# A change to a kernel

A Trainium2 kernel in Tile. Each change is traced through the code before it is run; then its result is given, and at the end why.

## The inputs

From the reference program:

~~~python
D_MODEL = 1024
BATCH = 1
SEQ = 1024
DEPTH = 2
A_HEADS = 8
A_HEAD_DIM = 64
A_WIDTH = A_HEADS * A_HEAD_DIM
A_KV_RANK = 128
IDX_HEADS = 8
IDX_DIM = 64
TOPK_MAX = 256
Q_BLOCK = 128
POOL_WINDOWS = (2, 4, 8, 16)
POOL_WIDTH = D_MODEL - A_WIDTH
POOL_GROUP = POOL_WIDTH // len(POOL_WINDOWS)
EVEN_SPLITS = (A_WIDTH, A_WIDTH + A_KV_RANK, A_WIDTH + A_KV_RANK + IDX_HEADS * IDX_DIM, A_WIDTH + A_KV_RANK + IDX_HEADS * IDX_DIM + IDX_DIM, A_WIDTH + A_KV_RANK + IDX_HEADS * IDX_DIM + IDX_DIM + IDX_HEADS)
EVEN_IN = EVEN_SPLITS[-1] + POOL_WIDTH
C_HEADS = 8
C_HEAD_DIM = 128
C_WIDTH = C_HEADS * C_HEAD_DIM
CONV_WIDTH = 4
CHUNK = 64
ODD_SPLITS = (3 * C_WIDTH, 4 * C_WIDTH, 4 * C_WIDTH + C_HEADS)
ODD_IN = 4 * C_WIDTH + 2 * C_HEADS
D_FF = 4 * D_MODEL
N_EVEN = (DEPTH + 1) // 2
N_ODD = DEPTH // 2
ROPE_THETA = 10000.0
NORM_EPS = 1e-6
NEG_SCORE = -1e30
kernel_name = 'hybrid_dsa_pool_gdn_trunk'
~~~

The reference program's inputs, by name, type and shape:

~~~text
x: float32 [1, 1024, 1024]
mix_norm: float32 [2, 1024]
mlp_norm: float32 [2, 1024]
w_ff1: float32 [2, 1024, 4096]
w_ff2: float32 [2, 4096, 1024]
ev_w_in: float32 [1, 1024, 1736]
ev_kv_norm: float32 [1, 128]
ev_w_uk: float32 [1, 128, 64]
ev_w_uv: float32 [1, 128, 64]
ev_pool_w: float32 [1, 4, 128, 128]
ev_pool_scale: float32 [1, 512]
ev_w_out: float32 [1, 1024, 1024]
od_w_in: float32 [1, 1024, 4112]
od_conv_w: float32 [1, 4, 3072]
od_a_log: float32 [1, 8]
od_dt_bias: float32 [1, 8]
od_o_norm: float32 [1, 128]
od_w_out: float32 [1, 1024, 1024]
final_norm: float32 [1024]
~~~

## The kernel

This version passes the check below. Parts that the changes do not touch are left out, as marked.

~~~python
from collections import deque
from contextlib import ExitStack, nullcontext
from itertools import chain
import numpy as np
import concourse.bass as bass
import concourse.tile as tile
from concourse import mybir
from concourse._compat import with_exitstack
F32 = mybir.dt.float32
F32R = mybir.dt.float32r
BF16 = mybir.dt.bfloat16
I32 = mybir.dt.int32
U32 = mybir.dt.uint32
U16 = mybir.dt.uint16
AF = mybir.ActivationFunctionType
OP = mybir.AluOpType
P = 128
D = 1024
L = 1024
HL = 512
KT = D // P
NH = 8
EPS = 1e-6
NEG = -1e30
FF = 4096
T_COLS, T_ROWS = 5.6, 1.4
TOPK = 256
LEVELS = (2, 4, 8, 16, 32, 64)
STAGGER = 8
FILL = (5.6, 4.7)
BANKS = {"even": {"g": 2, "o": 1, "t": 5}, "odd": {"g": 2, "o": 1, "d": 2, "t": 3}}
C_ID, C_ONE = 0, P
C_ALL = P + 2
C_SWAP, C_CAUS = 0, P
C_WSEL = 3 * P
C_CNT = C_WSEL + 8
C_EVEN = C_CNT + 64
C_TRI, C_DM, C_LM, C_M1, C_I32, C_LV = 0, P, 2 * P, 3 * P, 3 * P + 32, 3 * P + 64
C_ODD = C_LV + 16 * 4
R_MIX = 0
R_MLP = 16
R_FIN = 32
R_PSC = 40
R_KVN = 44
R_ON = 45
R_CONV = 46
R_ALOG = R_CONV + 96
R_DT = R_ALOG + 8
R_N = R_DT + 8
def const_tables():
    i = np.arange(P)
    a, b = i[:, None], i[None, :]
    c = np.zeros((P, C_ALL), np.float32)
    c[:, C_ID:C_ID + P] = a == b
    c[:, C_ONE:C_ONE + 2] = 1.0
    e = np.zeros((P, C_EVEN), np.float32)
    e[:, C_SWAP:C_SWAP + P] = a == (b ^ 32)
    e[:, C_CAUS + P:C_CAUS + 2 * P] = np.where(b <= a, 0.0, NEG)
    for h in range(8):
        e[64 + h, C_WSEL + h] = 1.0
    for g, w in enumerate((2, 4, 8, 16)):
        e[:, C_CNT + 16 * g:C_CNT + 16 * (g + 1)] = 1.0 / np.minimum(np.arange(16) + 1, w).astype(np.float32)
    o = np.zeros((P, C_ODD), np.float32)
# ... lines 64 to 68 left out
    o[:, C_I32:C_I32 + 32] = at == cols
    for n, lv in enumerate(LEVELS[:4]):
        odd = cols[(cols // lv) % 2 == 1][None, :]
        o[:, C_LV + 16 * n:C_LV + 16 * (n + 1)] = (at // (2 * lv) == odd // (2 * lv)) & ((at // lv) % 2 == 0)
    r = np.arange(40)[:, None]
    sel = (r % 32 == np.arange(8)[None, :]).astype(np.float32)
    return {"ca": c, "ce": e, "co": o, "cs": sel}
def rope_table():
    inv = np.float32(10000.0) ** (-np.arange(0, 64, 2, dtype=np.float32) / np.float32(64))
    ang = np.arange(L, dtype=np.float32)[:, None] * inv[None, :].astype(np.float32)
    p = np.arange(P)
    cos = np.cos(ang).T[p % 32]
    sin = np.sin(ang).T[p % 32] * np.where((p % 64) < 32, -1.0, 1.0).astype(np.float32)[:, None]
    t = np.stack([cos, sin], axis=1).astype(np.float32)
    return np.ascontiguousarray(t.reshape(P, 2, 2, HL).transpose(2, 0, 1, 3).reshape(2, P, 2 * HL))
KEYS = ["ckv", "kiwi"] + [("qi", p) for p in range(4)]
EVEN_A = KEYS + [("u", 0), ("u", 1), ("u", 2), ("q", 0), ("u", 3), ("q", 1), ("q", 2), ("q", 3)]
EVEN_B = KEYS + [("u", p) for p in range(4)] + [("q", p) for p in range(4)]
HELD = 2
BESIDE = (4.0, 3.4, 2.2, 6.0)
class Ring:
    def __init__(self, pool, name, n, cols, usual=None):
        self.pool, self.name, self.n, self.cols, self.usual = pool, name, n, cols, usual or cols
        self.count = 0
    def get(self, dtype=F32, cols=None):
        c = cols or self.usual
        self.count += 1
        assert c * mybir.dt.size(dtype) <= 4 * self.cols
        return self.pool.tile([P, c], dtype, name=self.name, tag=self.name, bufs=self.n)
    def parts(self):
        return self.get(F32R)
class Trunk:
    def __init__(self, ctx, tc, I, out):
        self.tc, self.nc, self.I, self.out = tc, tc.nc, I, out
        nc = self.nc
        self.stack = ctx
        cp = self.pool("consts")
        self.sm = self.pool("small", 2)
        nc.scalar.preload_act_table_set("exp_and_others")
        self.ca = cp.tile([P, C_ALL], F32, name="ca")
        self.prm = cp.tile([P, R_N], F32, name="prm")
        self.ident, self.ones = self.ca[:, C_ID:C_ID + P], self.ca[:, C_ONE:C_ONE + 2]
        wp = self.pool("weights")
        self.W, self.WM, self.raw = Ring(wp, "w", 4, 512), Ring(wp, "wm", 4, 512), Ring(wp, "raw", 4, 512)
        mp = self.pool("common")
        self.X, self.Y, self.T = Ring(mp, "x", 8, 1024), Ring(mp, "y", 4, 1024), Ring(mp, "temps", 5, 528, 512)
        self.H = [Ring(mp, f"h{n}", 8, 512) for n in range(2)]
        self.act, self.acts, self.searching = self.Y, deque(maxlen=3), True
        self.background, self.masked, self.pace, self.solo = [], {0, 1}, 3, False
    def pool(self, name, bufs=1, stack=None, side=None):
        return (stack or self.stack).enter_context(
            self.tc.tile_pool(name=name, bufs=bufs, side=side, reuse_waits="tile"))
    def c(self, at, n=P):
        return self.cx[:, at:at + n]
    def banks(self, name, stack):
        self.n_banks = BANKS[name]
        self.ps = stack.enter_context(self.tc.tile_pool(name=f"psum {name}", bufs=1, space=bass.MemoryType.PSUM,
                                                        reuse_waits="tile"))
    def bank(self, tag="t"):
        tag = tag if tag in self.n_banks else "t"
        return self.ps.tile([P, 512], F32, name=f"ps_{tag}", tag=tag, bufs=self.n_banks[tag])
    def small(self, n, name, bufs=2):
        return self.sm.tile([P, n], F32, name=name, tag=name, bufs=bufs)
    def copy(self, out, in_):
        self.nc.scalar.activation(out, in_, AF.Copy)
    def rest(self, lo, full, hi, pool=True):
        eng = self.nc.gpsimd if pool else self.nc.vector
        eng.tensor_tensor(lo, full, hi.bitcast(F32), op=OP.subtract)
    def split(self, out, full, pool=True):
        self.copy(out[:, 0:512], full)
        self.rest(out[:, 512:1024], full, out[:, 0:512], pool)
    def plan(self, **streams):
        self.queue = {n: deque(t) for n, t in streams.items()}
        self.ready = {n: deque() for n in streams}
        self.rings, self.ahead, self.loaded = {}, {}, dict.fromkeys(streams, 0)
        for n in streams:
            self.room(n, self.WM if n == "m" else self.W)
    def room(self, st, *rings, ahead=None):
        self.rings[st] = rings
        self.ahead[st] = sum(r.n // 2 for r in set(rings)) - 1 if ahead is None else ahead
    def prefetch(self, st, n):
        nc = self.nc
        while self.queue[st] and len(self.ready[st]) < n:
            key, src, cols = self.queue[st].popleft()
            rings = self.rings[st]
            ring = rings[self.loaded[st] % len(rings)]
            self.loaded[st] += 1
            hi, lo = ring.get(F32R)[:, :cols], ring.get(F32R)[:, :cols]
            full = self.raw.get()[:, :cols]
            nc.sync.dma_start(full, src)
            self.copy(hi, full)
            self.rest(lo, full, hi)
            self.ready[st].append((key, hi, lo, ring))
    def chunk(self, key, st="a"):
        self.prefetch(st, 1)
        k, hi, lo, _ = self.ready[st].popleft()
        assert k == key, (k, key)
        self.prefetch(st, self.ahead[st])
        return hi, lo
    def columns(self, key, st="a", cols=P):
        for n in range(2):
            yield [t.rearrange("p (k c) -> p k c", k=KT // 2) for t in self.chunk((key, n), st)]
    def last_matmul(self):
        return next(i for i in reversed(self.nc.cur_bb.bb.instructions) if i.engine == mybir.EngineType.PE)
    def tick(self, n=1):
        for _ in range(n):
            for g in list(self.background):
                if self.step_background(g) is self:
                    self.background.remove(g)
    def step_background(self, g):
        with self.tc.high_priority(offset=50) if self.searching else nullcontext():
            return next(g, self)
    def drain(self):
        while self.background:
            self.tick()
    def mm3(self, ps, wh, wl, xh, xl, start, stop):
        mm = self.nc.tensor.matmul
        mm(ps, wh, xh, start=start, stop=False)
        mm(ps, wh, xl, start=False, stop=False)
        mm(ps, wl, xh, start=False, stop=stop)
    def project(self, key, x, cols=P, tag="g", st="a"):
        ps = self.bank(tag)
        for n, w in enumerate(self.columns(key, st, cols)):
            for j in range(KT // 2):
                k = n * KT // 2 + j
                self.mm3(ps[:cols], w[0][:, j], w[1][:, j], x[k][:, 0:512], x[k][:, 512:1024], k == 0, k == KT - 1)
        self.tick(self.pace)
        return ps
    def rsqrt(self, m, n, out=None):
        v = self.nc.vector
        y = self.small(n, "rs_y") if out is None else out
        t = self.small(n, "rs_t")
        v.tensor_scalar(t.bitcast(I32), m.bitcast(I32), 1, None, op0=OP.logical_shift_right)
        v.tensor_scalar(y.bitcast(I32), t.bitcast(I32), -1, 0x5F3759DF, op0=OP.mult, op1=OP.add)
        for _ in range(3):
            v.scalar_tensor_tensor(t, y, -0.5, y, op0=OP.mult, op1=OP.mult)
            v.tensor_tensor(t, t, m, op=OP.mult)
            v.scalar_tensor_tensor(y, t, 1.5, y, op0=OP.add, op1=OP.mult)
        return y
    def over_partitions(self, cols):
        ps = self.bank()
        for c in range(4):
            self.nc.tensor.transpose(ps[:, c * P:(c + 1) * P], cols[:, c:c + 1].to_broadcast([P, P]), self.ident)
        return ps
    def rstd(self, sq, n):
        return self.over_partitions(self.rstd_cols(sq, n))
    def rstd_cols(self, sq, n, out=None):
        nc = self.nc
        ps = self.bank()
        for c in range(4):
            nc.tensor.matmul(ps[:, 2 * c:2 * c + 2], sq[:, c * P:(c + 1) * P], self.ones[:, 0:2], start=True, stop=True)
        m = self.small(4, "rs_m")
        nc.vector.tensor_scalar(m, ps[:, :8].rearrange("p (c x) -> p c x", x=2)[:, :, 0], 1.0 / n, EPS,
                                op0=OP.mult, op1=OP.add)
        return self.rsqrt(m, 4, out)
    def norm_scale(self, h):
        return self.rstd(self.squares(h), D)
    def squares(self, h):
        acc = None
        for t in h:
            acc = self.add_square(acc, t)
        return acc
    def add_square(self, acc, t):
        sq = self.T.get()
        self.nc.scalar.activation(sq, t, AF.Square)
        if acc is None:
            return sq
        self.nc.vector.tensor_tensor(acc, acc, sq, op=OP.add)
        return acc
    def norm(self, h, gain, ring=None):
        return self.normed(h, gain, self.norm_scale(h), ring)
    def normed(self, h, gain, r, ring=None):
        x = []
        for k in range(KT):
            f = self.T.get()
            self.nc.vector.scalar_tensor_tensor(f, h[k], self.prm[:, gain + k:gain + k + 1], r, op0=OP.mult, op1=OP.mult)
            s = (ring or self.X).parts()
            self.split(s, f, k % 2 == 0)
            x.append(s)
        return x
    def rotate(self, p, ps2, s, p_in_psum=False):
        nc = self.nc
        cos, sin = self.ropes[s][:, 0:512], self.ropes[s][:, 512:1024]
        t1, r = self.T.get(), self.T.get()
        (nc.vector if p_in_psum else nc.gpsimd).tensor_tensor(t1, p, cos, op=OP.mult)
        nc.vector.tensor_tensor(r, ps2, sin, op=OP.mult)
        nc.vector.tensor_tensor(r, r, t1, op=OP.add)
        return r
    def key_stacks(self, r, ring):
        s = ring.parts()
        self.split(s, r, False)
        return s
    def query_stacks(self, p, s, ring):
        nc = self.nc
        r = self.rotate(*p, s)
        q = ring.parts()
        a, b = q[:, 0:512], q[:, 512:1024]
        self.copy(a[0:64], r[0:64])
        self.copy(b[64:128], r[64:128])
        eng = nc.vector if s else nc.gpsimd
        eng.tensor_tensor(a[64:128], r[0:64], a[0:64].bitcast(F32), op=OP.subtract)
        eng.tensor_tensor(b[0:64], r[64:128], b[64:128].bitcast(F32), op=OP.subtract)
        return q
    def scores(self, q, j, keys, n, i):
        out = []
        for c in range(i // 4 + 1):
            w = min(512, (i + 1) * P - c * 512)
            ps = self.bank()
            lhs = q[:, n * 512 + j * P:n * 512 + (j + 1) * P]
            for v in range(2):
                self.nc.tensor.matmul(ps[:, :w], lhs, keys[c][:, v * 512:v * 512 + w], start=v == 0, stop=v == 1)
            out.append((c * 512, w, ps))
        return out
    def gained(self, h, k, x):
        nc = self.nc
        f, gain = self.T.get(), self.prm[:, R_MIX + k:R_MIX + k + 1]
        nc.vector.tensor_scalar(f, h[k], gain, None, op0=OP.mult)
        t = self.X.parts()
        nc.scalar.activation(t[:, 0:512], h[k], AF.Copy, scale=gain)
        self.rest(t[:, 512:1024], f, t[:, 0:512], k % 2 == 0)
        x.append(t)
    def even_scales(self, acc):
        r = self.rstd_cols(acc, D, self.small(4, "even_r"))
        n8 = self.small(4, "even_n8")
        self.nc.vector.tensor_scalar(n8, r, -0.125, None, op0=OP.mult)
        r8 = self.small(4, "even_r8")
        self.nc.vector.tensor_scalar(r8, r, 0.125, None, op0=OP.mult)
        self.scales.append((r, n8, r8))
    def even_first(self):
        nc = self.nc
        nc.sync.dma_start(self.prm, self.I["prm"])
        h, x = [self.H[0].get() for _ in range(KT)], []
        self.h[0] = h
        load = lambda k: nc.sync.dma_start(h[k], self.I["xt"][k * P:(k + 1) * P, 0:HL])
        load(0)
        keys, ws = (("ckv", P), ("kiwi", 72)), [[], []]
        pss = [self.bank("g") for _ in keys]
        acc = self.T.get()
        for k in range(KT):
            if k < 4:
                self.prefetch("a", k + 1)
                t, n = self.ready["a"][k], k // 2
                ws[n].append([w.rearrange("p (k c) -> p k c", k=KT // 2) for w in t[1:3]])
            if k + 1 < KT:
                load(k + 1)
            if k == KT - 2:
                nc.sync.dma_start(self.ca, self.I["ca"])
                nc.sync.dma_start(self.cx, self.I["ce"])
            self.gained(h, k, x)
            sq = self.T.get() if k else acc
            nc.scalar.activation(sq, h[k], AF.Square)
            if k:
                nc.vector.tensor_tensor(acc, acc, sq, op=OP.add)
            for n in range(2):
                for kk in range(k + 1) if (n, k) == (1, 3) else () if n and k < 3 else (k,):
                    w, j = ws[n][kk // 4], kk % 4
                    self.mm3(pss[n][:keys[n][1]], w[0][:, j], w[1][:, j], x[kk][:, 0:512],
                             x[kk][:, 512:1024], kk == 0, kk == KT - 1)
        for key, _ in keys:
            for n in range(2):
                self.chunk((key, n))
        self.even_scales(acc)
        pss.append(self.project(EVEN_A[2], x, tag="t"))
        self.copy(self.rb, self.over_partitions(self.scales[0][0]))
        return x, pss
    def even_second(self):
        nc = self.nc
        hs = []
        for k in range(0, KT, 2):
            t = self.PB.get().rearrange("p (k t) -> p k t", k=2)
            nc.sync.dma_start(t, self.I["xt"][k * P:(k + 2) * P, HL:L].rearrange("(k p) t -> p k t", k=2))
            hs += [t[:, 0], t[:, 1]]
        self.even_scales(self.squares(hs))
        return hs
    def even_latent(self, s, ps):
        nc = self.nc
        sq, cf = self.T.get(), self.A.get()
        nc.vector.tensor_tensor(cf, ps, self.rb, op=OP.mult)
        nc.scalar.activation(sq, cf, AF.Square)
        yield
        rope = self.RO.get()
        nc.sync.dma_start(rope, self.I["rope"][s])
        self.ropes.append(rope)
        y = self.rstd_cols(sq, P)
        yield
        r = self.over_partitions(y)
        nc.vector.scalar_tensor_tensor(cf, cf, self.prm[:, R_KVN:R_KVN + 1], r, op0=OP.mult, op1=OP.mult)
        yield
        p1, p2 = self.bank(), self.bank()
        nc.tensor.matmul(p1, self.wkv[:, 0:128], cf, start=True, stop=True)
        nc.tensor.matmul(p2, self.wkv[:, 128:256], cf, start=True, stop=True)
        self.kst.append(self.key_stacks(self.rotate(p1, p2, s, True), self.KS))
        pv = self.bank()
        for j in range(4):
            nc.tensor.matmul(pv[:, j * 64:(j + 1) * 64], cf[:, j * P:(j + 1) * P], self.wkv[:, 256:320],
                             start=True, stop=True)
        va = self.VA.get()
        self.copy(va, pv[:, :256])
        self.vau.append(va)
    def even_index_keys(self, s, ps):
        nc = self.nc
        kw = self.A.get()
        nc.vector.tensor_tensor(kw[:72], ps[:72], self.rb[:72], op=OP.mult)
        yield
        p1, p2 = self.bank(), self.bank()
        for ps, w in ((p1, self.ident), (p2, self.c(C_SWAP))):
            for at in (0, 64):
# ... lines 376 to 385 left out
        self.wis.append(wi)
    def swapped(self, ps, raw=False):
        pc = ps
        if not raw:
            pc = self.A.get()
            self.copy(pc, ps)
        ps2 = self.A.get()
        for at in range(0, P, 32):
            self.nc.sync.dma_start(ps2[at:at + 32], pc[at ^ 32:(at ^ 32) + 32])
        return pc, ps2
    def even_index(self, s, p, ps):
        pc = self.swapped(ps)
        yield
        self.qis.append(self.query_stacks(pc, s, self.Y))
        if s == 0:
            yield
            for _ in self.index_scores(s, p):
                pass
    def index_scores(self, s, p):
# ... lines 405 to 430 left out
        if p == 3:
            self.drain()
            self.background.append(self.topk((4, 5, 6, 7), 2) if s else self.topk((2, 3), 1))
            self.pace = 0 if s else 3
    def even_kept(self, s, key, ps):
        raw = self.H[1].get()
        self.copy(raw, ps)
        self.kept.append((key, raw))
        yield
    def even_query(self, s, p, ps):
        pc = self.swapped(ps, s == 1)
        yield
        self.qs[s].append(self.query_stacks(pc, s, self.Q))
# ... lines 444 to 456 left out
        cur, st = u, 1
# ... lines 458 to 470 left out
        for _ in range(2):
# ... lines 472 to 474 left out
        py = self.bank()
        self.mm3(py, self.pw[0][:, g * P:(g + 1) * P], self.pw[1][:, g * P:(g + 1) * P],
                 pp[:, 0:512], pp[:, 512:1024], True, True)
        nc.scalar.activation(pl, py, AF.Copy, scale=self.prm[:, R_PSC + g:R_PSC + g + 1])
        self.yb[s].append(pl)
    def even_steps(self, s, x, keys, first=()):
        first = deque(first)
        late = {"ckv": self.even_latent, "kiwi": self.even_index_keys, "qi": self.even_index, "u": self.even_pool,
                "q": self.even_query}
        for key in keys:
            name, *n = [key] if isinstance(key, str) else key
            ps = first.popleft() if first else self.project(key, x, 72 if name == "kiwi" else P)
            g = self.even_kept(s, key, ps) if s and name in "uq" else late[name](s, *n, ps)
            next(g)
            self.step_late()
            self.late.append(g)
            yield
    def step_late(self):
        for g in list(self.late):
            if next(g, self) is self:
                self.late.remove(g)
    def topk(self, blocks, nv):
        nc = self.nc
        v = nc.vector
        G = len(blocks)
        small = lambda name: self.small(G, f"tk{G}_{name}", bufs=1)
# ... lines 501 to 506 left out
        col = lambda t, g: t[:, g:g + 1]
        def count(g, th, op, of=None):
            v.tensor_scalar(junk[:, :size[g]], sc[g] if of is None else of, th, 0.0, op0=op, op1=OP.add,
                            accum_out=col(cnt, g))
        def halves(g):
            return sc[g].bitcast(U16).rearrange("p (n two) -> p n two", two=2)
        def turn(g):
            v.tensor_scalar(sc[g], sc[g], col(sg, g), None, op0=OP.mult)
# ... lines 515 to 561 left out
        for g in range(G):
# ... lines 563 to 574 left out
            self.masked.add(blocks[g])
    def probs(self, i, par, q, ring, total):
        nc = self.nc
        nk = i + 1
# ... lines 579 to 593 left out
    def values(self, i, prs, out):
        nc = self.nc
        nk = i + 1
        for at in range(0, nk, 4):
# ... lines 598 to 608 left out
            for kb in range(n):
                va = self.vau[at // 4][:, kb * 64:(kb + 1) * 64]
                for par in range(2):
                    nc.tensor.matmul(out[par * 64:(par + 1) * 64], va, pts[par][:, kb * P:(kb + 1) * P],
                                     start=at + kb == 0, stop=at + kb == nk - 1)
    def attend(self, blocks, qs, ring, ya):
        nc = self.nc
        units = [(p, i) for p in range(4) for i in blocks]
        ready, at = deque(), {}
        for unit in units + [None]:
# ... lines 619 to 634 left out
            if unit is None or len(ready) > 1:
# ... lines 636 to 638 left out
                if n == 3:
# ... lines 640 to 646 left out
                    ya.append(y)
    def even_out(self, s, ya, yb, ring):
        nc = self.nc
        y = []
        for b in yb:
            t = ring.parts()
            self.split(t, b)
            y.append(t)
        yield
        y = ya + y
        for m in range(KT):
            if s == 0:
                h = self.h[0][m]
            else:
                h = self.h[1][m] = self.H[1].get()
                nc.sync.dma_start(h, self.I["xt"][m * P:(m + 1) * P, HL:L])
            ps = self.bank("g")
            for n, w in enumerate(self.columns(("eo", m))):
                for j in range(KT // 2):
                    k = (KT // 2 * n + j + KT // 2) % KT
                    self.mm3(ps, w[0][:, j], w[1][:, j], y[k][:, 0:512], y[k][:, 512:1024], n + j == 0,
                             n == 1 and j == KT // 2 - 1)
            nc.vector.tensor_tensor(h, ps, h, op=OP.add)
            yield
    def squared(self, ps):
        nc = self.nc
        r, y = self.T.get(), self.act.parts()
        self.acts.append(self.act)
        with self.tc.high_priority(offset=100):
            nc.scalar.activation(r, ps, AF.Relu)
            nc.scalar.activation(y[:, 0:512], r, AF.Square)
            nc.vector.scalar_tensor_tensor(ps, ps, 0.0, r, op0=OP.max, op1=OP.mult)
            self.rest(y[:, 512:1024], ps, y[:, 0:512], False)
        return y
    def accumulate(self, key, st, a, s, chunks=range(4)):
        nc = self.nc
        for c in chunks:
            w = [t.rearrange("p (n c) -> p n c", n=2) for t in self.chunk((key, c), st)]
            for m in (2 * c, 2 * c + 1):
                ps, cs = self.bank("t" if self.solo and m % 2 else "d"), slice(m % 2 * P, (m % 2 + 1) * P)
                for n in range(2):
                    self.mm3(ps, w[0][:, n, cs], w[1][:, n, cs], a[n][:, 0:512], a[n][:, 512:1024], n == 0, n == 1)
                h = self.h[s][m]
                nc.vector.tensor_tensor(h, ps, h, op=OP.add)
                yield T_ROWS
    def mlp_order(self):
        for g in range(FF // 256 + 1):
            for n in range(2):
                yield (g if g < FF // 256 else None), n, g - 1, (2 * n, 2 * n + 1)
    def mlp_half(self, l, s, x):
        a = {}
        for g, n, before, chunks in self.mlp_order():
            if g is not None:
                ps = self.project(("f1", l, 2 * g + n), x, st="m")
                if n == 0:
                    a[g] = [self.squared(ps)]
                self.pending = n == 1
                yield T_COLS
            if before >= 0:
                yield from self.accumulate(("f2", l, before), "m", a[before], s, chunks)
            if g is not None and n == 1:
                a[g].append(self.squared(ps))
                self.pending = False
    def mlp_units(self, l):
        out = []
        for g, n, before, chunks in self.mlp_order():
            if g is not None:
                out += [((("f1", l, 2 * g + n), c), self.I["w1"][l, 2 * g + n][:, c * 512:(c + 1) * 512], 512)
                        for c in range(2)]
            if before >= 0:
                out += [((("f2", l, before), c), self.I["w2"][l, before, c], 512) for c in chunks]
        return out
    def silu(self, y):
        t = self.T.get()
        self.nc.scalar.activation(t, y, AF.Tanh)
        self.nc.vector.scalar_tensor_tensor(y, t, 1.0, y, op0=OP.add, op1=OP.mult)
# ... lines 723 to 725 left out
        ps = self.bank("g")
# ... lines 727 to 765 left out
        ps = self.project(("oi", s, h, n), x)
        acc = self.Q.get()
# ... lines 768 to 787 left out
    def odd_head(self, s, h, q, k, v, z, G, ys):
        nc = self.nc
        ve, te, ac = nc.vector, nc.tensor, nc.scalar
        C, O = self.C, self.O
# ... lines 792 to 796 left out
        st = self.small(32, "st", bufs=4)
# ... lines 798 to 801 left out
        sq, kd, vb = C.get(), O["kd"].get(), O["vb"].get()
# ... lines 803 to 810 left out
        pq, sq = self.bank(), C.get()
# ... lines 812 to 898 left out
        S = self.state[:, h * P:(h + 1) * P]
        po = self.bank("o")
        for c in chunks:
# ... lines 902 to 912 left out
            if s == 0 or c < 3:
                p2 = p1[:, 2 * P:3 * P]
                te.matmul(p2, kd[:, cs(c)], n, start=True, stop=True)
                if first:
                    ve.tensor_copy(S, p2)
# ... lines 918 to 922 left out
        for c in chunks:
            ac.activation(on[:, cs(c)], po[:, cs(c)], AF.Square, accum_out=oss[:, c:c + 1])
        ve.scalar_tensor_tensor(orr, oss, 1.0 / P, ssq, op0=OP.mult, op1=OP.add)
        orr = self.rsqrt(orr, 4)
        ve.tensor_tensor(r3(on), r3(po), bc(orr), op=OP.mult)
        yield
        pt = self.bank()
        for c in chunks:
            te.transpose(pt[:, cs(c)], on[:, cs(c)], self.ident)
        ve.scalar_tensor_tensor(on, pt, self.prm[:, R_ON:R_ON + 1], z, op0=OP.mult, op1=OP.mult)
        self.live -= 1
        y = self.YH[h % 2].parts()
        self.split(y, on, False)
        ys[s, h] = y
    def odd_heads(self, x, fills):
        seq = [(s, h) for s in range(2) for h in range(NH)]
        x, G, qkvz, ys = [x, None], [None, None], {}, {}
        outs, written = deque(), [0, 0]
        def project(i):
            s, h = seq[i]
            if h == 0 and s == 1:
                x[s] = self.normed(self.h[s], R_MIX + 8, self.norm_scale(self.h[s]))
                yield
            t = []
            for n in range(4):
                while self.live == self.Q.n:
                    yield
                t.append(self.odd_project(s, h, n, x[s]))
                yield
                if h == 0 and n == 1:
                    G[s] = self.odd_gates(x[s], self.grow)
                    yield
            qkvz[i] = t
        def output(s, h):
            for _ in range(5):
                yield
            a = [ys.pop((s, h - 1 + n)) for n in range(2)]
            yield from self.accumulate(("oo", s, h // 2), "o", a, s)
            written[s] += 1
        def head(i):
            s, h = seq[i]
            yield from self.odd_head(s, h, *qkvz.pop(i), G[s], ys)
            if h % 2:
                outs.append(output(s, h))
        def step(gen):
            return next(gen, self) is not self
        self.live = 0
        ahead, nxt, fill, due, above = None, 2, fills[0](), 0.0, False
        for _ in range(6):
            next(fill)
        for _ in chain(project(0), project(1)):
# ... lines 974 to 1009 left out
    def odd_units(self):
        I = self.I
        seq = [(s, h) for s in range(2) for h in range(NH)]
        return ([((("oi", s, h, n), c), I["woi"][n * 8 + h][:, c * 512:(c + 1) * 512], 512)
                 for s, h in seq for n in range(4) for c in range(2)],
                [((("oo", s, p), c), I["woo"][p, c], 512) for s in range(2) for p in range(NH // 2) for c in range(4)])
    def even_units(self):
        I = self.I
        halves = lambda k, src, n: [((k, c), src[:, c * n:(c + 1) * n], n) for c in range(2)]
        u = {k: halves(k, I["wei"][n], 512) for k, n in [("ckv", 4)] + [(("qi", p), 5 + p) for p in range(4)]
             + [(("u", p), 9 + p) for p in range(4)] + [(("q", p), p) for p in range(4)]}
        u.update({"kiwi": halves("kiwi", I["wkw"], 288), "pool": [(("pool", 0), I["wpool"], 512)]})
        out = []
        for m in range(KT):
            t = halves(("eo", m), I["weo"][m], 512)
            out += [(t[1 - n][0][:1] + (n,), *t[1 - n][1:]) for n in range(2)]
        first = EVEN_A.copy()
        first.insert(first.index(("u", 0)) + 3, "pool")
        units = lambda keys: list(chain(*(u[k] for k in keys)))
        return units(first + EVEN_B[:-HELD]) + out + units(EVEN_B[-HELD:] + ["pool"]) + out
    def even(self):
        nc, I = self.nc, self.I
        take = lambda g, n=1: [next(g, None) for _ in range(n)]
        with ExitStack() as st:
            ep = self.pool("even", stack=st, side="left")
            self.mask = {i: ep.tile([P, (i + 1) * P], BF16, name=f"mask{i}") for i in range(2, KT)}
            self.KS, self.VA = Ring(ep, "keys", 2, 1024), Ring(ep, "values", 2, 256)
            self.Q, self.A = Ring(ep, "q", 4, 1024), Ring(ep, "at", 4, 512)
            self.PB, self.rb = Ring(ep, "probs", 4, 1024), ep.tile([P, 512], F32, name="rb")
            self.room("a", self.W, self.WM, self.W, self.WM, self.W)
            self.kst, self.vau, self.kis, self.ropes = [], [], [], []
            st2 = st.enter_context(ExitStack())
            tp = self.pool("topk", stack=st2, side="right")
            self.JK = Ring(tp, "junk", 2, 512)
            self.score = {i: tp.tile([P, (i + 1) * P], F32, name=f"score{i}") for i in range(4, KT)}
            ya, self.yb, self.qs, self.wis, self.late = [], [[], []], [[], []], [], []
            with ExitStack() as st3:
                pp = self.pool("even project", stack=st3, side="right")
                self.cx = pp.tile([P, C_EVEN], F32, name="ce")
                self.uhist = pp.tile([P, 64], F32, name="uhist")
                self.KI, self.RO = Ring(pp, "ki", 2, 1024), Ring(pp, "rope", 1, 1024)
                self.wkv, self.YB = pp.tile([P, 320], F32, name="wkv"), Ring(pp, "yb", 4, 512)
                self.scales, self.qis, self.kept = [], [], []
                x, first = self.even_first()
                nc.sync.dma_start(self.wkv, I["wkv"])
                for n, _ in enumerate(self.even_steps(0, x, EVEN_A, first)):
                    if n == 7:
                        hs = self.even_second()
                x = []
                for k in range(KT):
                    self.gained(hs, k, x)
                self.copy(self.rb, self.over_partitions(self.scales[1][0]))
                att = self.attend(range(4), self.qs[0], self.PB, ya)
                for _ in self.even_steps(1, x, EVEN_B[:-HELD]):
                    take(att, 3)
                for _ in att:
                    self.step_late()
                self.room("a", self.W)
                acc, done = None, 0
                for _ in self.even_out(0, ya, self.yb[0], self.PB):
                    if done:
                        acc = self.add_square(acc, self.h[0][done - 1])
                    done += 1
                r = self.over_partitions(self.rstd_cols(acc, D))
                for _ in self.even_steps(1, x, EVEN_B[-HELD:]):
                    pass
                x0 = self.normed(self.h[0], R_MLP, r)
                self.act = self.PB
                fill, due = self.mlp_half(0, 0, x0), 0.0
                def beside(us):
                    nonlocal due
                    due += us
                    while due > 0:
                        due -= next(fill)
                for p in range(4):
                    for _ in self.index_scores(1, p):
                        beside(BESIDE[0])
                for (name, n), raw in self.kept:
                    g = {"u": self.even_pool, "q": self.even_query}[name](1, n, raw)
                    next(g)
                    self.step_late()
                    self.late.append(g)
                    beside(BESIDE[1])
                    self.tick(1)
                while self.late:
                    beside(BESIDE[1])
                    self.tick(1)
                    self.step_late()
            wp = self.pool("early", stack=st, side="left")
            self.room("m", self.WM, Ring(wp, "wme", 4, 512))
            while self.background:
                beside(BESIDE[1] if self.searching else BESIDE[3])
                self.tick(1)
            beside(BESIDE[3])
            st2.close()
            with ExitStack() as st2:
                pb = Ring(self.pool("attend1", stack=st2, side="right"), "probs1", 4, 1024)
                ya = []
                att = self.attend(range(4, 8), self.qs[1], pb, ya)
                with self.tc.issue_after(self.last_matmul()):
                    next(att)
                for _ in att:
                    beside(BESIDE[2])
            for _ in self.even_out(1, ya, self.yb[1], self.Y):
                pass
            self.room("m", self.WM)
            self.act = self.Y
            while self.pending or self.PB in self.acts or any(t[3] is not self.WM for t in self.ready["m"]):
                next(fill)
        return fill
    def odd(self, x, fills):
        nc, I = self.nc, self.I
        with ExitStack() as st:
            op = self.pool("odd", stack=st)
            self.Q, self.C, self.C2 = Ring(op, "qkvz", 10, 512), Ring(op, "delta", 3, 512), Ring(op, "dy", 2, 256)
            self.YH = [Ring(op, "yh", 1, 1024), self.Y]
            self.O = {n: Ring(op, n, 2, 512) for n in ("kd", "vb", "at", "lm")}
            self.O.update({n: Ring(op, n, 2, 128) for n in ("xtc", "xxc")})
            self.room("m", self.WM)
            self.room("a", self.W, ahead=1)
            self.room("o", Ring(op, "wo", 2, 512), ahead=0)
            self.O["vn"] = Ring(op, "vn", 3, 128)
            self.xx, self.xt = [op.tile([P, 512], F32, name=f"xx{k}") for k in range(2)], op.tile([P, 512], F32, name="xt")
            for t in self.xx + [self.xt]:
                nc.gpsimd.memset(t, 0.0)
            self.cx = op.tile([P, C_ODD], F32, name="co")
            nc.sync.dma_start(self.cx, I["co"])
            self.ealog = op.tile([P, 8], F32, name="ealog")
            nc.scalar.activation(self.ealog, self.prm[:, R_ALOG:R_ALOG + 8], AF.Exp)
            wr = self.T.get(cols=128)
            nc.sync.dma_start(wr, I["wba"])
            self.wba_h, self.wba_l = (op.tile([P, 128], F32R, name=f"wba{n}") for n in range(2))
            self.copy(self.wba_h, wr)
            self.rest(self.wba_l, wr, self.wba_h)
            self.conv = op.tile([P, 96], F32, name="conv")
            nc.vector.tensor_scalar(self.conv, self.prm[:, R_CONV:R_CONV + 96], 0.5, None, op0=OP.mult)
            self.chist = op.tile([P, 72], F32, name="chist")
            self.state = op.tile([P, 1024], F32, name="state")
            self.grow = op.tile([40, 512], F32R, name="grow")
            self.sel = op.tile([40, 8], F32R, name="sel")
            t = self.T.get()
            nc.sync.dma_start(t[:40, 0:8], I["cs"])
            self.copy(self.sel, t[:40, 0:8])
            nc.scalar.activation(self.grow, self.cx[:40, 0:512], AF.Copy, scale=0.0)
            return self.odd_heads(x, fills)
    def finish(self, s):
        nc = self.nc
        r = self.norm_scale(self.h[s])
        for k in range(KT):
            o = self.T.get()
            nc.vector.scalar_tensor_tensor(o, self.h[s][k], self.prm[:, R_FIN + k:R_FIN + k + 1], r,
                                           op0=OP.mult, op1=OP.mult)
            nc.sync.dma_start(self.out[k * P:(k + 1) * P, s * HL:(s + 1) * HL], o)
    def alone(self, fill, name, after):
        with ExitStack() as st:
            self.room("m", self.WM, Ring(self.pool(name, stack=st), f"wm {name}", 6, 512))
            self.solo = True
            while len(self.queue["m"]) > after + 8:
                next(fill)
            self.room("m", self.WM)
            for _ in fill:
                pass
            self.solo = False
    def run(self):
        a, b = self.odd_units()
        m = [self.mlp_units(l) for l in range(2)]
        self.plan(a=self.even_units() + a, o=b, m=m[0] + m[0] + m[1] + m[1])
        self.h = [[None] * KT, [None] * KT]
        with ExitStack() as st:
            self.banks("even", st)
            fill = self.even()
        self.banks("odd", self.stack)
        XB = Ring(self.pool("second"), "xb", 8, 1024)
        x = self.normed(self.h[1], R_MLP, self.norm_scale(self.h[1]), XB)
        self.alone(fill, "below", 3 * len(m[0]))
        below = lambda: self.mlp_half(0, 1, x)
        above = lambda: self.mlp_half(1, 0, self.normed(self.h[0], R_MLP + 8, self.norm_scale(self.h[0]), XB))
        fill = self.odd(self.norm(self.h[0], R_MIX + 8), [below, above])
        x = self.normed(self.h[1], R_MLP + 8, self.norm_scale(self.h[1]))
        for _ in fill:
            pass
        self.finish(0)
        self.alone(self.mlp_half(1, 1, x), "above", 0)
        self.finish(1)
def layouts(x, mix_norm, mlp_norm, w_ff1, w_ff2, ev_w_in, ev_kv_norm, ev_w_uk, ev_w_uv, ev_pool_w, ev_pool_scale,
            ev_w_out, od_w_in, od_conv_w, od_a_log, od_dt_bias, od_o_norm, od_w_out, final_norm):
    c = np.ascontiguousarray
    def tiles(w):
        k, n = w.shape
        return c(w.reshape(k // P, P, n // P, P).transpose(2, 1, 0, 3).reshape(n // P, P, k))
    def rows(w, n):
        return c(w.reshape(KT, P, n).transpose(1, 0, 2).reshape(P, KT * n))
    def pairs(w):
        return c(w.reshape(-1, 2, P, 4, 256).transpose(0, 3, 2, 1, 4).reshape(-1, 4, P, 512))
    cols = lambda v: np.asarray(v).reshape(-1, P).T
    ei, oi = ev_w_in[0], od_w_in[0]
    uk, uv = ev_w_uk[0], ev_w_uv[0]
    sw = np.concatenate([uk[:, 32:], uk[:, :32]], axis=1)
    prm = np.concatenate([cols(mix_norm), cols(mlp_norm), cols(final_norm), cols(ev_pool_scale), cols(ev_kv_norm),
                          cols(od_o_norm), cols(od_conv_w[0])]
                         + [np.broadcast_to(t[0], (P, 8)) for t in (od_a_log, od_dt_bias)], axis=1)
    return {
        "xt": c(x[0].T), **const_tables(), "prm": c(prm), "rope": rope_table(),
        "wei": tiles(c(np.concatenate([ei[:, :1152], ei[:, 1224:]], axis=1))), "wkw": rows(ei[:, 1152:1224], 72),
        "wkv": c(np.concatenate([uk, uk, sw, sw, uv], axis=1)),
# ... lines 1215 to 1218 left out
@with_exitstack
def trunk(ctx: ExitStack, tc: tile.TileContext, I, out):
    Trunk(ctx, tc, I, out).run()
def kernel(**inputs):
# ... lines 1223 to 1225 left out
    arrays, I = {}, {}
    for name, a in layouts(**{k: np.asarray(v) for k, v in inputs.items()}).items():
        arrays[f"in_{name}_dram"] = a
        I[name] = nc.dram_tensor(f"in_{name}_dram", a.shape, mybir.dt.from_np(a.dtype), kind="ExternalInput").ap()
    out = nc.dram_tensor("out_0_dram", (D, L), F32, kind="ExternalOutput").ap()
# ... lines 1231 to 1235 left out
~~~

## The check

Each version is built for the chip and then run in the instruction-level simulator with its race detector on. The run must end, and the outputs must be finite and agree with the reference within bounds. A version can fail by a data race, a semaphore race, a deadlock, NaN or inf, wrong values, a read of memory that it has not written, or a refusal by the build. The simulator fills memory that was never written with NaN and refuses most reads of bytes that still belong to an earlier tile. Tile gives a tile its slot at its first write; tiles of one tag take their slots in the order in which the code first writes them, while other ready work may be reordered; a deadlock over slots is found when the kernel is built.

## Change 1, to the kernel above

~~~diff
--- before.py
+++ after.py
@@ -85,11 +85,11 @@
 EVEN_A = KEYS + [("u", 0), ("u", 1), ("u", 2), ("q", 0), ("u", 3), ("q", 1), ("q", 2), ("q", 3)]
 EVEN_B = KEYS + [("u", p) for p in range(4)] + [("q", p) for p in range(4)]
 HELD = 2
-BESIDE = (4.0, 3.4, 2.2, 6.0)
+BESIDE = (4.0, 2.6, 3.2, 5.0)
 class Ring:
     def __init__(self, pool, name, n, cols, usual=None):
         self.pool, self.name, self.n, self.cols, self.usual = pool, name, n, cols, usual or cols
-        self.count = 0
+        self.count, self.loads = 0, deque([0] * max(1, n // 2), maxlen=max(1, n // 2))
     def get(self, dtype=F32, cols=None):
         c = cols or self.usual
         self.count += 1
@@ -109,7 +109,7 @@
         self.prm = cp.tile([P, R_N], F32, name="prm")
         self.ident, self.ones = self.ca[:, C_ID:C_ID + P], self.ca[:, C_ONE:C_ONE + 2]
         wp = self.pool("weights")
-        self.W, self.WM, self.raw = Ring(wp, "w", 4, 512), Ring(wp, "wm", 4, 512), Ring(wp, "raw", 4, 512)
+        self.W, self.WM, self.raw = Ring(wp, "w", 2, 512), Ring(wp, "wm", 4, 512), Ring(wp, "raw", 4, 512)
         mp = self.pool("common")
         self.X, self.Y, self.T = Ring(mp, "x", 8, 1024), Ring(mp, "y", 4, 1024), Ring(mp, "temps", 5, 528, 512)
         self.H = [Ring(mp, f"h{n}", 8, 512) for n in range(2)]
@@ -140,7 +140,7 @@
     def plan(self, **streams):
         self.queue = {n: deque(t) for n, t in streams.items()}
         self.ready = {n: deque() for n in streams}
-        self.rings, self.ahead, self.loaded = {}, {}, dict.fromkeys(streams, 0)
+        self.rings, self.ahead, self.loaded = {}, {}, 0
         for n in streams:
             self.room(n, self.WM if n == "m" else self.W)
     def room(self, st, *rings, ahead=None):
@@ -151,8 +151,9 @@
         while self.queue[st] and len(self.ready[st]) < n:
             key, src, cols = self.queue[st].popleft()
             rings = self.rings[st]
-            ring = rings[self.loaded[st] % len(rings)]
-            self.loaded[st] += 1
+            ring = min(rings, key=lambda r: r.loads[0])
+            self.loaded += 1
+            ring.loads.append(self.loaded)
             hi, lo = ring.get(F32R)[:, :cols], ring.get(F32R)[:, :cols]
             full = self.raw.get()[:, :cols]
             nc.sync.dma_start(full, src)
@@ -213,15 +214,29 @@
     def rstd(self, sq, n):
         return self.over_partitions(self.rstd_cols(sq, n))
     def rstd_cols(self, sq, n, out=None):
-        nc = self.nc
         ps = self.bank()
+        self.add_columns(ps, sq, True, True)
+        return self.rstd_of(ps, n, out)
+    def add_columns(self, ps, sq, start, stop):
         for c in range(4):
-            nc.tensor.matmul(ps[:, 2 * c:2 * c + 2], sq[:, c * P:(c + 1) * P], self.ones[:, 0:2], start=True, stop=True)
+            self.nc.tensor.matmul(ps[:, 2 * c:2 * c + 2], sq[:, c * P:(c + 1) * P], self.ones[:, 0:2],
+                                  start=start, stop=stop)
+    def summed_squares(self, h):
+        ps = self.bank()
+        for k, t in enumerate(h):
+            sq = self.T.get()
+            self.nc.scalar.activation(sq, t, AF.Square)
+            self.add_columns(ps, sq, k == 0, k == KT - 1)
+        return ps
+    def rstd_of(self, ps, n, out=None):
+        nc = self.nc
         m = self.small(4, "rs_m")
         nc.vector.tensor_scalar(m, ps[:, :8].rearrange("p (c x) -> p c x", x=2)[:, :, 0], 1.0 / n, EPS,
                                 op0=OP.mult, op1=OP.add)
         return self.rsqrt(m, 4, out)
-    def norm_scale(self, h):
+    def norm_scale(self, h, sums=False):
+        if sums:
+            return self.over_partitions(self.rstd_of(self.summed_squares(h), D))
         return self.rstd(self.squares(h), D)
     def squares(self, h):
         acc = None
@@ -236,7 +251,7 @@
         self.nc.vector.tensor_tensor(acc, acc, sq, op=OP.add)
         return acc
     def norm(self, h, gain, ring=None):
-        return self.normed(h, gain, self.norm_scale(h), ring)
+        return self.normed(h, gain, self.norm_scale(h, True), ring)
     def normed(self, h, gain, r, ring=None):
         x = []
         for k in range(KT):
@@ -280,15 +295,13 @@
             out.append((c * 512, w, ps))
         return out
     def gained(self, h, k, x):
-        nc = self.nc
-        f, gain = self.T.get(), self.prm[:, R_MIX + k:R_MIX + k + 1]
-        nc.vector.tensor_scalar(f, h[k], gain, None, op0=OP.mult)
+        nc, gain = self.nc, self.prm[:, R_MIX + k:R_MIX + k + 1]
         t = self.X.parts()
         nc.scalar.activation(t[:, 0:512], h[k], AF.Copy, scale=gain)
-        self.rest(t[:, 512:1024], f, t[:, 0:512], k % 2 == 0)
+        nc.vector.scalar_tensor_tensor(t[:, 512:1024], h[k], gain, t[:, 0:512].bitcast(F32), op0=OP.mult, op1=OP.subtract)
         x.append(t)
-    def even_scales(self, acc):
-        r = self.rstd_cols(acc, D, self.small(4, "even_r"))
+    def even_scales(self, ps):
+        r = self.rstd_of(ps, D, self.small(4, "even_r"))
         n8 = self.small(4, "even_n8")
         self.nc.vector.tensor_scalar(n8, r, -0.125, None, op0=OP.mult)
         r8 = self.small(4, "even_r8")
@@ -303,7 +316,7 @@
         load(0)
         keys, ws = (("ckv", P), ("kiwi", 72)), [[], []]
         pss = [self.bank("g") for _ in keys]
-        acc = self.T.get()
+        sums = self.bank()
         for k in range(KT):
             if k < 4:
                 self.prefetch("a", k + 1)
@@ -311,14 +324,14 @@
                 ws[n].append([w.rearrange("p (k c) -> p k c", k=KT // 2) for w in t[1:3]])
             if k + 1 < KT:
                 load(k + 1)
+            if k == 3:
+                nc.sync.dma_start(self.ca, self.I["ca"])
             if k == KT - 2:
-                nc.sync.dma_start(self.ca, self.I["ca"])
                 nc.sync.dma_start(self.cx, self.I["ce"])
             self.gained(h, k, x)
-            sq = self.T.get() if k else acc
+            sq = self.T.get()
             nc.scalar.activation(sq, h[k], AF.Square)
-            if k:
-                nc.vector.tensor_tensor(acc, acc, sq, op=OP.add)
+            self.add_columns(sums, sq, k == 0, k == KT - 1)
             for n in range(2):
                 for kk in range(k + 1) if (n, k) == (1, 3) else () if n and k < 3 else (k,):
                     w, j = ws[n][kk // 4], kk % 4
@@ -327,7 +340,7 @@
         for key, _ in keys:
             for n in range(2):
                 self.chunk((key, n))
-        self.even_scales(acc)
+        self.even_scales(sums)
         pss.append(self.project(EVEN_A[2], x, tag="t"))
         self.copy(self.rb, self.over_partitions(self.scales[0][0]))
         return x, pss
@@ -338,7 +351,7 @@
             t = self.PB.get().rearrange("p (k t) -> p k t", k=2)
             nc.sync.dma_start(t, self.I["xt"][k * P:(k + 2) * P, HL:L].rearrange("(k p) t -> p k t", k=2))
             hs += [t[:, 0], t[:, 1]]
-        self.even_scales(self.squares(hs))
+        self.even_scales(self.summed_squares(hs))
         return hs
     def even_latent(self, s, ps):
         nc = self.nc
@@ -941,7 +954,7 @@
         def project(i):
             s, h = seq[i]
             if h == 0 and s == 1:
-                x[s] = self.normed(self.h[s], R_MIX + 8, self.norm_scale(self.h[s]))
+                x[s] = self.norm(self.h[s], R_MIX + 8)
                 yield
             t = []
             for n in range(4):
@@ -1036,7 +1049,8 @@
             self.KS, self.VA = Ring(ep, "keys", 2, 1024), Ring(ep, "values", 2, 256)
             self.Q, self.A = Ring(ep, "q", 4, 1024), Ring(ep, "at", 4, 512)
             self.PB, self.rb = Ring(ep, "probs", 4, 1024), ep.tile([P, 512], F32, name="rb")
-            self.room("a", self.W, self.WM, self.W, self.WM, self.W)
+            self.W2 = Ring(ep, "w2", 2, 512)
+            self.room("a", self.W, self.WM, self.W2)
             self.kst, self.vau, self.kis, self.ropes = [], [], [], []
             st2 = st.enter_context(ExitStack())
             tp = self.pool("topk", stack=st2, side="right")
@@ -1064,7 +1078,7 @@
                     take(att, 3)
                 for _ in att:
                     self.step_late()
-                self.room("a", self.W)
+                self.room("a", self.W, self.W2)
                 acc, done = None, 0
                 for _ in self.even_out(0, ya, self.yb[0], self.PB):
                     if done:
@@ -1110,8 +1124,9 @@
                     next(att)
                 for _ in att:
                     beside(BESIDE[2])
-            for _ in self.even_out(1, ya, self.yb[1], self.Y):
-                pass
+            for n, _ in enumerate(self.even_out(1, ya, self.yb[1], self.Y)):
+                if n == KT - 1:
+                    self.room("a", self.W)
             self.room("m", self.WM)
             self.act = self.Y
             while self.pending or self.PB in self.acts or any(t[3] is not self.WM for t in self.ready["m"]):
@@ -1126,8 +1141,9 @@
             self.O = {n: Ring(op, n, 2, 512) for n in ("kd", "vb", "at", "lm")}
             self.O.update({n: Ring(op, n, 2, 128) for n in ("xtc", "xxc")})
             self.room("m", self.WM)
-            self.room("a", self.W, ahead=1)
-            self.room("o", Ring(op, "wo", 2, 512), ahead=0)
+            more = Ring(op, "wo", 4, 512)
+            self.room("a", self.W, more, ahead=1)
+            self.room("o", more, ahead=0)
             self.O["vn"] = Ring(op, "vn", 3, 128)
             self.xx, self.xt = [op.tile([P, 512], F32, name=f"xx{k}") for k in range(2)], op.tile([P, 512], F32, name="xt")
             for t in self.xx + [self.xt]:
@@ -1154,7 +1170,7 @@
             return self.odd_heads(x, fills)
     def finish(self, s):
         nc = self.nc
-        r = self.norm_scale(self.h[s])
+        r = self.norm_scale(self.h[s], s == 1)
         for k in range(KT):
             o = self.T.get()
             nc.vector.scalar_tensor_tensor(o, self.h[s][k], self.prm[:, R_FIN + k:R_FIN + k + 1], r,
@@ -1181,6 +1197,7 @@
         self.banks("odd", self.stack)
         XB = Ring(self.pool("second"), "xb", 8, 1024)
         x = self.normed(self.h[1], R_MLP, self.norm_scale(self.h[1]), XB)
+        self.prefetch("a", 1)
         self.alone(fill, "below", 3 * len(m[0]))
         below = lambda: self.mlp_half(0, 1, x)
         above = lambda: self.mlp_half(1, 0, self.normed(self.h[0], R_MLP + 8, self.norm_scale(self.h[0]), XB))
~~~

### Trace

1. Hunks in order.
   - `BESIDE` changes three pacing numbers.
   - `Ring` gains `loads`, a deque of `n//2` zeros.
   - Ring "w" drops from 4 to 2 slots.
   - `loaded` becomes one integer, and `prefetch` picks its ring by the oldest `loads[0]`.
   - `rstd_cols` is divided into `add_columns`, `summed_squares` and `rstd_of`. `norm_scale` gains `sums`, and `norm` passes True.
   - `gained` drops temp `f` and its subtract. One vector instruction writes the low half.
   - `even_scales` takes a PSUM tile.
   - `even_first` replaces the SBUF `acc` by a "t" bank `sums`. The load of `self.ca` moves from k == 6 to k == 3, and each k calls `add_columns`.
   - `even_second` uses `summed_squares`, and `project` in `odd_heads` calls `norm`.
   - Ring "w2" (2 slots) is added, and the rooms of stream a change.
   - `even_out(1)` narrows the room at n == 7.
   - Ring "wo" grows from 2 to 4 slots and is shared by streams a and o.
   - `finish(1)` uses the PSUM sums, and `run` adds `self.prefetch("a", 1)`.

2. Space. "w" loses 2 x 512 x 4 = 4096 bytes a partition. In the even phase "w2" adds 4096, in the odd phase "wo" adds 4096. Net growth is zero in both, and less in between.

3. Ring selection in the even phase. With rooms (W, WM, W2), `ahead` is 1 + 2 + 1 - 1 = 3. The old set {W, WM} gave 2 + 2 - 1 = 3. Zeros tie, so `min` takes W for load 1, leaving loads[0] = 1. WM is next for load 2 (its deque is [0, 2]) and again for load 3 ([2, 3]), then W2 for load 4. Load 5 compares 1, 2 and 4 and returns to W. The popped unit plus three ahead make four pairs, and the pair reused is that of the oldest load. With something already in `ready`, `chunk` loads only after the pop of the next unit, when the previous unit's matmuls are already traced (those that read the "pool" unit for g = 1 to 3 apart). Question: can a load overwrite an unread pair here? With stream a alone, no.

4. The narrowing in `even_out(1)`. The first yield (n = 0) follows the splits, and m = 6 yields n = 7. At that point `ahead` was 1, so `ready` holds chunk 0 of m = 7. `room("a", self.W)` sets `ahead` to 0. Chunk 0 is popped with nothing loaded behind it, then the other chunk goes into W and is popped. No odd unit sits in W2 when the even pool closes. The later `prefetch("a", 1)` fills the single W pair, which outlives that pool. Closed.

5. Sharing "wo". Stream a has `ahead=1`, stream o `ahead=0`. The two pairs of "wo" could hold an unread a-unit while several o-units are loaded. Whether three o loads happen between two a chunks is decided by the fill loop of `odd_heads`, whose deciding lines are left out. This stays open and does not carry the verdict.

6. `gained`. `t[:, 0:512]` is written by ScalarE, then read with `bitcast(F32)` by `nc.vector.scalar_tensor_tensor(t[:, 512:1024], h[k], gain, ...)`. All operands are SBUF, `gain` is a [P, 1] pointer scalar, and the halves do not overlap. The value is h*gain - hi, as before. The removed temp had no other reader. `self.prm` is loaded at the top of `even_first`. Legal and defined.

7. Who writes the operand of the new matmuls? `add_columns` reads `self.ones[:, 0:2]`, which is `self.ca[:, C_ONE:C_ONE + 2]`. In `__init__`, `self.ca` is only created by `cp.tile`. `run` goes through `plan`, `banks` and `even` to `even_first`, and the first DMA there loads `self.prm`. The only printed load of `self.ca` is `if k == 3: nc.sync.dma_start(self.ca, self.I["ca"])`.

8. The loop by hand.
   - k = 0: `prefetch("a", 1)`, `load(1)`, no `ca` load, `gained`, Square, then `self.add_columns(sums, sq, True, False)`. Four matmuls read columns 128 and 129 of `ca`, which nothing has written.
   - k = 1 and k = 2: the same, another eight matmuls on unwritten bytes.
   - k = 3: the DMA is traced before `add_columns`, so from here the ones are ordered behind it.
   - k = 7: stop=True, with `ca` present.

   Before the change, the first use of `self.ones` was `self.even_scales(acc)` after the loop, behind the k == 6 load.

9. Does any dependency put the k = 3 load ahead of the earlier reads? Dependencies follow traced accesses. For k = 0 to 2 the read comes first and the DMA second, which gives a write-after-read edge: the load must wait for those matmuls. No reordering can repair this. The tile also has no slot before its first write, which is this DMA. The reads therefore touch a tile without written contents on every schedule. If they were allowed to run, NaN fill would enter `sums`.

10. The accumulation flags, independently of step 9. At k = 0 all four column groups use start=True in one bank over all 128 partitions. The Trainium skill's PSUM page states that such a matmul clears the written-bits of the whole 2 KiB bank in the quadrants it writes.
    - c = 0 sets the bits of columns 0-1, and c = 1 clears them and sets 2-3.
    - c = 2 clears again and sets 4-5, and c = 3 leaves only 6-7 set.
    - At k = 1, start=False, columns 0-5 find clear bits and overwrite, so the k = 0 square sum is lost. Columns 6-7 add.
    - From k = 2 to k = 7 all columns add.

    Three of the four 128-token blocks then miss one eighth of the sum. The scale is high by about sqrt(8/7), near 7 percent. `summed_squares` has the same form, so `even_second`, `norm` and `finish(1)` would be wrong too, the last directly in the output. The old single matmuls, each start and stop, did not accumulate and were safe.

11. PSUM room. `sums` holds one of five "t" banks through the loop. The two projection tiles use "g", and the later `project(..., tag="t")` and transposes find others. No slot cycle appears.

12. Weighing. Two faults are certain. On a chip the lost first sum (step 10) yields finite wrong values, but only if the operands are defined. The read of `self.ca` at k = 0 comes among the very first matmuls and precedes the only write of that tile in the code order. The expected first failure is a read of memory never written. A complaint about the same read at build time is the nearest alternative, and the open question on "wo" ranks last.

Verdict before the run: it reads memory that it has not written, or goes out of bounds (chance of passing: 2 in 100).

### Result

The version read memory that it had not written, or went out of bounds.

~~~text
RuntimeError: Attempt to read data for sbuf tensor ca_62 (id: 6) accessed memory that's uninitialized
~~~

## Trying a fix

Steps 7 to 9 found this: `ca_62` is `self.ca`, read through `self.ones` at k = 0, ahead of its load at k = 3. The load must be traced before the first `add_columns`. Step 10's repeated start flags need the second edit, one start for each bank.

~~~diff
--- before.py
+++ after.py
@@ -221,5 +221,5 @@
         for c in range(4):
             self.nc.tensor.matmul(ps[:, 2 * c:2 * c + 2], sq[:, c * P:(c + 1) * P], self.ones[:, 0:2],
-                                  start=start, stop=stop)
+                                  start=start and c == 0, stop=stop)
     def summed_squares(self, h):
         ps = self.bank()
@@ -325,5 +325,5 @@
             if k + 1 < KT:
                 load(k + 1)
-            if k == 3:
+            if k == 0:
                 nc.sync.dma_start(self.ca, self.I["ca"])
             if k == KT - 2:
~~~

The constants now land before all 32 matmuls. The k = 0, c = 0 matmul clears the bank's written-bits; the other three overwrite clear columns, and k = 1 to 7 add everywhere. This relies on c = 0 staying first in the TensorE queue. No tile or slot is added. The earlier version already built, which eases the doubt over the shared "wo" slots; later run-time faults remain possible. Chance of passing: 85 in 100.

The patched version stopped with an error in the simulator.

~~~text
RuntimeError: I-253: start=False matmul into ps_t_108 outside an open accumulation group in that PSUM bank (none started, already stopped, or the data belongs to another group): missing start=True?
~~~

### A second try, on top of the first

The first fault is gone: the `ca_62` read no longer appears, and another fault now shows. The first patch fell short on the second one. It kept four column groups as one bank group, with one start at c == 0 but a stop at each c. At k = 7 the c = 0 matmul stops the group, so c = 1 is start=False outside it; in `rstd_cols` the same happens at once. `ps_t_108` is likely `sums`. The message does not say which c or k failed, nor whether columns untouched by the starting matmul would count. A repair must give every accumulation one region, one start and one stop. Summing all 512 tokens into a row does that; the row is turned to columns afterwards by closed single matmuls.

~~~diff
--- before.py
+++ after.py
@@ -216,10 +216,17 @@
     def rstd_cols(self, sq, n, out=None):
         ps = self.bank()
-        self.add_columns(ps, sq, True, True)
+        self.to_columns(ps, sq, self.ones[:, 0:2])
         return self.rstd_of(ps, n, out)
+    def to_columns(self, ps, t, ones):
+        for c in range(4):
+            self.nc.tensor.matmul(ps[:, 2 * c:2 * c + 2], t[:, c * P:(c + 1) * P], ones, start=True, stop=True)
     def add_columns(self, ps, sq, start, stop):
-        for c in range(4):
-            self.nc.tensor.matmul(ps[:, 2 * c:2 * c + 2], sq[:, c * P:(c + 1) * P], self.ones[:, 0:2],
-                                  start=start and c == 0, stop=stop)
+        self.nc.tensor.matmul(ps[0:2, :], self.ones[:, 0:2], sq, start=start, stop=stop)
+    def summed(self, ps):
+        row = self.T.get()
+        self.copy(row[0:1, :], ps[0:1, :])
+        out = self.bank()
+        self.to_columns(out, row[0:1, :], self.ones[0:1, 0:2])
+        return out
     def summed_squares(self, h):
         ps = self.bank()
@@ -228,5 +235,5 @@
             self.nc.scalar.activation(sq, t, AF.Square)
             self.add_columns(ps, sq, k == 0, k == KT - 1)
-        return ps
+        return self.summed(ps)
     def rstd_of(self, ps, n, out=None):
         nc = self.nc
@@ -341,5 +348,5 @@
             for n in range(2):
                 self.chunk((key, n))
-        self.even_scales(sums)
+        self.even_scales(self.summed(sums))
         pss.append(self.project(EVEN_A[2], x, tag="t"))
         self.copy(self.rb, self.over_partitions(self.scales[0][0]))
~~~

Each sum is now one [2, 512] region, started at k = 0 and stopped at k = 7, so both the group rule and the lost first term are settled. The row needs 2048 bytes of an existing "temps" slot, and the second bank follows the last read of the first. New risks are a slot cycle in "temps" held by left-out code, and a later fault in the shared rings; neither looks likely. Chance of passing: 83 in 100.

The patched version passed the check.

The run confirms both orders: the load of `ca` ahead of its readers, and each sum started once and stopped once. The patch cures both faults in the simulator (not run on a chip). It keeps the PSUM sums but gives up the direct column sums, adding a row copy and a bank for each sum. Eight row matmuls and four that turn the row stand in for 32 column matmuls. "A repair must give every accumulation one region" is too strong: the message asks for a group still open in the bank, and a single stop at the last matmul of k = 7 might give that. The second try changed the stops and the regions together, so its pass does not tell whether the simulator refused the early stop or columns that the starting matmul had not written.

## Why change 1 failed

The rule that decides the first fault is the check's own: a read needs an earlier write, and Tile orders conflicting accesses as the code traces them. Before the change `ones` was first read by `even_scales(acc)`, after the loop and behind the load.

Two rules bear on the second fault. A start clears the written-bits of its whole bank in the quadrants it writes, as step 10 says. The simulator also wants each start=False matmul of this kernel inside a group still open in that bank. The old column matmuls were each a start and a stop, and none added onto an earlier one, so neither rule touched them.

A chip would be harmed, as the code shows: arbitrary SBUF contents would multiply the squares of k = 1 and 2, and in the last of the four column groups also those of k = 0, and so enter the scale of the first half of the tokens (not run). In the other three groups the repeated starts would lose the k = 0 sum, as step 10 says. The early stop would do no harm there; the Trainium skill's PSUM page gives the last-matmul flag no effect on hardware.

The trace in hindsight. The forecast was right. Steps 7 to 9 decided it, and the counts of four plus eight matmuls and of columns 128 and 129 hold.

Step 5 is false in "Whether three o loads happen": "wo" has 4 slots and each load takes two, so beside an unread a-unit in "wo" the second o load already needs the pair of the first o load again. That step rested on left-out lines. The patched version keeps the shared ring, so its pass settles the doubt for the build and simulator.

Step 10 named a second fault, lost sums through repeated `start=True` in one bank. Its bit trace agrees with the PSUM page. No run shows this fault alone: the first message came before any sum could be compared. The first try mended the start and left a stop on each column group; the simulator refused a start=False matmul in it, most likely the one after the first stop. The patched version has neither, since each sum is one region.

To carry over. When a sum moves into a loop as matmuls against a constant, check that the constant's load is traced before the first of them. Where several column groups accumulate in one PSUM bank, check also that no later start clears the written-bits of a sum that is still being added to, and that a stop leaves no later start=False matmul outside an open group in that bank, which this simulator refused here. Giving each sum a single region, with one start and one stop, is the form that passed here.
